# A change to a kernel

A Trainium2 kernel in Tile. Each change is traced through the code before it is run; then its result is given, and at the end why.

## The inputs

From the reference program:

~~~python
D_MODEL = 1024
BATCH = 1
SEQ = 512
DEPTH = 1
DEC_BATCH = 8
DEC_SEQ = 8
PAST_LEN = 1024
PAGE_SIZE = 128
CHUNK = 128
A_WIDTH = D_MODEL
A_GROUPS = 8
A_GDIM = A_WIDTH // A_GROUPS
N_HEADS = 16
HEAD_DIM = 64
N_KV_HEADS = 4
Q_PER_KV = N_HEADS // N_KV_HEADS
WINDOW = 128
N_BUCKETS = 32
MAX_DISTANCE = 128
D_FF = -(-8 * D_MODEL // (3 * 256)) * 256
DEEPNORM_ALPHA = (2 * DEPTH) ** 0.25
DEEPNORM_BETA = (8 * DEPTH) ** -0.25
LN_EPS = 1e-5
NEG_INF = -1e30
O_U = 0
O_V = O_U + A_WIDTH
O_Q = O_V + A_WIDTH
O_K = O_Q + N_HEADS * HEAD_DIM
O_VV = O_K + N_KV_HEADS * HEAD_DIM
O_G = O_VV + N_KV_HEADS * HEAD_DIM
IN_WIDTH = O_G + 2 * D_MODEL
kernel_name = "hybrid_gmlp_swa_sink_decoder_step"
_drawn_inputs = setup_inputs
def setup_inputs(seed: int = 0) -> dict:
    key = jax.random.key(seed)
    ks = jax.random.split(key, 24)
    f32 = jnp.float32
    nrm = lambda k, shp, sc: jax.random.normal(k, shp, f32) * sc
    return {
        "x_prompt": nrm(ks[0], (BATCH, SEQ, D_MODEL), 1.0),
        "x_sample": nrm(ks[1], (DEC_BATCH, DEC_SEQ, D_MODEL), 1.0),
        "cache_swa_k": nrm(ks[2], (DEPTH, DEC_BATCH, WINDOW, N_KV_HEADS, HEAD_DIM), 1.0),
        "cache_swa_v": nrm(ks[3], (DEPTH, DEC_BATCH, WINDOW, N_KV_HEADS, HEAD_DIM), 1.0),
        "rel_bias": nrm(ks[4], (N_BUCKETS, N_HEADS), 0.5),
        "w_in": nrm(ks[5], (DEPTH, D_MODEL, IN_WIDTH), D_MODEL ** -0.5),
        "ln_v_g": 1.0 + nrm(ks[6], (DEPTH, A_WIDTH), 0.05),
        "ln_v_b": nrm(ks[7], (DEPTH, A_WIDTH), 0.02),
        "w_s": nrm(ks[8], (DEPTH, A_GROUPS, CHUNK, CHUNK), CHUNK ** -0.5),
        "b_s": 1.0 + nrm(ks[9], (DEPTH, A_GROUPS, CHUNK), 0.1),
        "sinks": nrm(ks[10], (DEPTH, N_HEADS), 0.5),
        "w_pa": nrm(ks[11], (DEPTH, A_WIDTH, D_MODEL), A_WIDTH ** -0.5),
        "w_pb": nrm(ks[12], (DEPTH, N_HEADS * HEAD_DIM, D_MODEL), (N_HEADS * HEAD_DIM) ** -0.5),
        "w_o": nrm(ks[13], (DEPTH, D_MODEL, D_MODEL), DEEPNORM_BETA * D_MODEL ** -0.5),
        "ln1_g": 1.0 + nrm(ks[14], (DEPTH, D_MODEL), 0.05),
        "ln1_b": nrm(ks[15], (DEPTH, D_MODEL), 0.02),
        "w_gate": nrm(ks[16], (DEPTH, D_MODEL, D_FF), D_MODEL ** -0.5),
        "w_up": nrm(ks[17], (DEPTH, D_MODEL, D_FF), D_MODEL ** -0.5),
        "w_down": nrm(ks[18], (DEPTH, D_FF, D_MODEL), DEEPNORM_BETA * D_FF ** -0.5),
        "ln2_g": 1.0 + nrm(ks[19], (DEPTH, D_MODEL), 0.05),
        "ln2_b": nrm(ks[20], (DEPTH, D_MODEL), 0.02),
    }
def setup_inputs(seed=0):
    import zlib
    import numpy as np
    out = dict(_drawn_inputs(seed))
    spreads = {}
    factors = {'ln_v_b': 2.873,
     'b_s': 3.162,
     'sinks': 27.002,
     'ln1_b': 2.772,
     'ln2_b': 2.951,
     'rel_bias': 3.268}
    for name, (base, spread) in spreads.items():
        noise = np.random.default_rng([zlib.crc32(name.encode()), seed]).standard_normal(out[name].shape)
        drawn = base * np.exp(spread * noise) if base else spread * noise
        out[name] = __import__('jax').numpy.asarray(drawn.astype(out[name].dtype))
    for name, factor in factors.items():
        out[name] = (out[name] * factor).astype(out[name].dtype)
    return out
~~~

## The kernel

This version passes the check below. Parts that the changes do not touch are left out, as marked.

~~~python
import math
from contextlib import ExitStack
import numpy as np
import concourse.bacc as bacc
import concourse.bass as bass
import concourse.tile as tile
from concourse import mybir
from concourse.bass_utils import run_bass_kernel_spmd
F32 = mybir.dt.float32
F32R = mybir.dt.float32r
I32 = mybir.dt.int32
AF = mybir.ActivationFunctionType
ALU = mybir.AluOpType
AX = mybir.AxisListType
P = 128
D = 1024
KC = D // P
NP = 512
NS = 64
NT = NP + NS
HB = NT // 2
NB = NP // P
H = 16
HD = 64
G = 4
DB = 8
DS = 8
W = 128
SK = W + DS
DFF = 2816
FC = DFF // P
ALPHA = 2.0 ** 0.25
EPS = 1e-5
NEG = -1e30
NBKT = 32
NBIAS = W + DS * SK
def _bucket(n):
    n = np.maximum(np.asarray(n, np.int32), 0)
    half = NBKT // 2
    nf = np.maximum(n, 1).astype(np.float32)
    large = half + (
        np.log(nf / np.float32(half)) / np.float32(math.log(128 / half)) * np.float32(NBKT - half)
    ).astype(np.int32)
    return np.where(n < half, n, np.minimum(large, NBKT - 1))
def _bias_selector():
    sel = np.zeros((NBKT + 1, NBIAS), np.float32)
    i = np.arange(W)
    sel[_bucket(-i % W), i] = 1.0
    t = np.arange(DS)[:, None]
    j = np.arange(SK)[None, :]
    dist = (t + W - j).reshape(-1)
    ok = (dist >= 0) & (dist < W)
    col = W + np.arange(DS * SK)
    sel[_bucket(dist)[ok], col[ok]] = 1.0
    sel[NBKT, col[~ok]] = NEG
    return sel
FILLS = [tuple(x) for x in "q3 u0 k1 q4 q5 u1 q6 q7 u2 u3 u4 u5 u6 u7 g0 g1".split()]
FILLS = [(k, int(c)) for k, c in FILLS]
HALVES = ((0, 0, HB), (1, HB, NT))
EARLY = ((0, 0, 2 * P), (1, 2 * P, NT))
class Builder:
    def __init__(self, ctx, tc, I, O):
        self.tc, self.nc, self.I, self.O = tc, tc.nc, I, O
        pool = lambda name, bufs, **k: ctx.enter_context(tc.tile_pool(name=name, bufs=bufs, **k))
        self.pk = pool("pk", 1)
        self.px = pool("px", 1)
        self.pc = pool("pc", 22)
        self.pr = pool("pr", 5)
        self.ps_ = pool("psg", 2)
        self.praw = pool("praw", 3)
        self.phi = pool("phi", 4)
        self.plo = pool("plo", 4)
        self.pst = pool("pst", 4)
        self.pd = pool("pd", 1, space=bass.MemoryType.DRAM)
        self.unit_no, self.raws, self.pieces = 0, [], []
    def C(self, shape, dt, name):
        return self.pc.tile([P] + shape, dt, tag="c", name=name)
    def R(self, shape, dt, name):
        return self.pr.tile([P] + shape, dt, tag="r", name=name)
    def SG(self, name):
        return self.ps_.tile([P, NT], F32, tag="sg", name=name)
    def PS(self, name):
        return self.pp.tile([P, 2, 512], F32, tag="ps", name=name)
    def bank(self, name):
        return self.pb.tile([P, 512], F32, tag="b", name=name)
    def ST(self, n, name):
        return self.pst.tile([P, n], F32, tag=name, name=name)
    def split(self, hi, lo, src):
        self.nc.scalar.copy(out=hi, in_=src)
        return self.nc.vector.tensor_tensor(out=lo, in0=src, in1=hi.bitcast(F32), op=ALU.subtract)
    def fetch(self, n, parts=1):
        while len(self.raws) <= min(n, self.I["wall"].shape[0] - 1):
            i = len(self.raws)
            raw = self.praw.tile([P, 1024], F32, tag="raw", name=f"raw{i}")
            for w in range(parts):
                s = slice(w * 1024 // parts, (w + 1) * 1024 // parts)
                self.nc.sync.dma_start(out=raw[:, s], in_=self.I["wall"][i][:, s])
            self.raws.append(raw)
    def convert(self, n, parts=1, roomy=()):
        while len(self.pieces) <= min(n, self.I["wall"].shape[0] - 1):
            i = len(self.pieces)
            self.fetch(i + 2)
            if i in roomy:
                hi, lo = (self.C([1024], F32R, f"{x}{i}") for x in ("hi", "lo"))
            else:
                hi = self.phi.tile([P, 1024], F32R, tag="hi", name=f"hi{i}")
                lo = self.plo.tile([P, 1024], F32R, tag="lo", name=f"lo{i}")
            for w in range(parts):
                s = slice(w * 1024 // parts, (w + 1) * 1024 // parts)
                self.last_split = self.split(hi[:, s], lo[:, s], self.raws[i][:, s])
            self.pieces.append((hi, lo))
    def unit(self, a, parts=1, ahead=1):
        n = self.unit_no
        self.unit_no += 1
        self.convert(n + ahead, parts)
        f = lambda t: t.rearrange("p (a b) -> p a b", a=a)
        return tuple(f(t) for t in self.pieces[n])
    def mm(self, out, l, r, start, stop):
        self.last_mm = self.nc.tensor.matmul(out, l, r, start=start, stop=stop)
    def fm(self, ps, u, act, blocks=HALVES, ks=range(KC)):
        wh, wl = u
        for k in ks:
            xh, xl = act(k)
            for w, xs in ((wh, (xh, xl)), (wl, (xh,))):
                for b, t0, t1 in blocks:
                    for i, x in enumerate(xs):
                        self.mm(
                            ps[:, b, : t1 - t0], w[:, k, :], x[:, t0:t1],
                            k == 0 and w is wh and i == 0, k == KC - 1 and w is wl,
                        )
    def tm(self, out, act, wh, wl, t, first, last):
        xh, xl, xs = act
        if t < NB:
            s = slice(t * P, (t + 1) * P)
            self.mm(out, xh[:, s], wh, first, False)
            self.mm(out, xh[:, s], wl, False, False)
            self.mm(out, xl[:, s], wh, False, last)
        else:
            self.mm(out, xs, wh, first, False)
            self.mm(out, xs, wl, False, last)
    def rstd(self, mv, r, n):
        self.nc.gpsimd.tensor_scalar_add(r[:n], mv[:n, 1:2], EPS)
        self.nc.gpsimd.tensor_tensor(out=r[:n], in0=r[:n], in1=self.mhalf[:n], op=ALU.pow)
    def stats(self, st, z, n, half):
        if half == 0:
            st = self.pst.tile([P, 12], F32, tag="lnst", name="lnst", bufs=6)
        self.nc.vector.bn_stats(
            out=st[:n, 6 * half : 6 * half + 6], in_=z[:n, 512 * half : 512 * half + 512])
        return st
    def layer_norm(self, st, z, n, g, b):
        nc = self.nc
        mv = self.ST(2, "lnmv")
        r = self.ST(1, "lnr")
        nc.vector.bn_aggr(out=mv[:n], in_=st[:n].rearrange("p (a b) -> p a b", a=2))
        self.rstd(mv, r, n)
        nc.vector.scalar_tensor_tensor(
            out=z[:n], in0=z[:n], scalar=mv[:n, 0:1], in1=g[:n], op0=ALU.subtract, op1=ALU.mult)
        nc.vector.scalar_tensor_tensor(
            out=z[:n], in0=z[:n], scalar=r[:n], in1=b[:n], op0=ALU.mult, op1=ALU.add)
    def bcast(self, dst, src):
        self.nc.sync.dma_start(out=dst, in_=src.to_broadcast([P, src.shape[-1]]))
    def build(self):
        psum = lambda name, bufs: self.tc.tile_pool(
            name=name, bufs=bufs, space=bass.MemoryType.PSUM, reuse_waits="tile")
        with psum("pp0", 3) as self.pp, psum("pb0", 2) as self.pb:
            self.constants()
            self.projections_and_attention()
        with psum("pp", 4) as self.pp:
            self.sample_first()
            self.gmlp()
            self.merge()
            self.output_projection()
            self.ffn()
        with psum("pb", 8) as self.pb:
            self.ffn_down()
    def constants(self):
        nc = self.nc
        self.ident = self.pk.tile([P, P], F32, name="ident")
        ones = self.SG("ones")
        nc.gpsimd.memset(ones[:, :P], 1.0)
        nc.vector.memset(ones[:, P : P + 1], 1.0)
        nc.scalar.copy(out=ones[:, P + 1 : P + 2], in_=ones[:, P : P + 1])
        nc.gpsimd.affine_select(
            out=self.ident[:], in_=ones[:, :P], pattern=[[1, P]], compare_op=ALU.is_equal,
            fill=0.0, base=0, channel_multiplier=-1)
        self.mhalf = self.pk.tile([P, 1], F32, name="mhalf")
        nc.gpsimd.memset(self.mhalf[:], -0.5)
    def warm_up(self):
        z = self.C([512], mybir.dt.bfloat16, "zero")
        self.nc.vector.memset(z[:], 0.0)
        ps = self.bank("warm")
        for _ in range(10):
            self.mm(ps, z[:, :P], z[:], True, True)
    def load_x(self):
        nc, xT = self.nc, self.I["xT"]
        r = [self.C([2, NT], F32, f"xraw{i}") for i in range(4)]
        self.xraw = [r[k // 2][:, k % 2] for k in range(KC)]
        nc.sync.dma_start(out=r[0][:, 0], in_=xT[:, 0])
        self.fetch(0, parts=2)
        nc.sync.dma_start(out=r[0][:, 1], in_=xT[:, 1])
        self.bias_lookup()
        nc.sync.dma_start(out=r[1][:], in_=xT[:, 2:4])
        self.fetch(1)
        nc.sync.dma_start(out=r[2][:], in_=xT[:, 4:6])
        nc.sync.dma_start(out=r[3][:], in_=xT[:, 6:8])
        self.fetch(2)
    def xact(self, k):
        return self.X[:, k, :NT], self.X[:, k, NT:]
    def bias_lookup(self):
        nc = self.nc
        n1 = NBKT + 1
        self.rb = rb = self.pk.tile([P, H], F32, name="rb")
        self.bout = []
        self.sel = sel = [self.C([w], F32, f"bsel{w}") for w in (512, NBIAS - 512)]
        nc.gpsimd.memset(rb[:n1], 1.0)
        nc.sync.dma_start(out=rb[:NBKT], in_=self.I["rel_bias"])
        nc.sync.dma_start(out=sel[0][:n1], in_=self.I["bias_sel"][:, :512])
    def bias_products(self, part):
        nc = self.nc
        n1 = NBKT + 1
        sel = self.sel[part]
        w = sel.shape[1]
        out = self.C([w], F32, f"bout{part}")
        self.bout.append(out)
        for c in range(0, w, 512):
            o = self.bank(f"bias{part}_{c}")[:H, : min(512, w - c)]
            self.mm(o, self.rb[:n1], sel[:n1, c : min(c + 512, w)], True, True)
            nc.vector.tensor_copy(out=out[:H, c : min(c + 512, w)], in_=o)
    def bias_tables(self):
        nc = self.nc
        cd = self.pd.tile([H, W, W], F32, name="circ")
        out0 = self.bout[0]
        nc.sync.dma_start(out=cd, in_=out0[:H, :W].unsqueeze(1).to_broadcast([H, W, W]))
        self.Bsel = [self.C([8, P], F32, f"Bsel{i}") for i in range(2)]
        for i in range(2):
            src = bass.AP(cd.tensor, cd.offset + 8 * i * W * W, [[W - 1, P], [W * W, 8], [1, P]])
            nc.sync.dma_start(out=self.Bsel[i][:], in_=src)
    def sample_bias(self):
        nc = self.nc
        sd = self.pd.tile([H, DS * SK], F32, name="samp")
        out0, out1 = self.bout
        self.bias_s = self.misc[:, 768:904]
        nc.sync.dma_start(out=sd[:, : 512 - W], in_=out0[:H, W:])
        nc.sync.dma_start(out=sd[:, 512 - W :], in_=out1[:H])
        nc.sync.dma_start(out=self.bias_s, in_=sd.rearrange("h (t j) -> (h t) j", t=DS))
    def evac_k(self, ps, c):
        nc = self.nc
        self.kt += [self.C([2, NT], F32R, f"kt{2 * c + i}") for i in range(2)]
        for i in range(2):
            t = self.kt[2 * c + i]
            s = slice(64 * i, 64 * i + 64)
            f = lambda a: a.rearrange("p (b c) -> p b c", b=2)
            hi = f(t[s, 0])
            for o in range(2):
                oo = slice(64 * o, 64 * o + 64)
                nc.scalar.copy(out=f(t[oo, 0]), in_=ps[s, :, :HB])
            for o in range(2):
                oo = slice(64 * o, 64 * o + 64)
                nc.vector.tensor_tensor(
                    out=f(t[oo, 1]), in0=ps[s, :, :HB], in1=hi.bitcast(F32), op=ALU.subtract)
        nc.scalar.copy(out=self.kraw[:, c, :], in_=ps[:, 1, HB - 192 : HB])
    def evac_q(self, ps, c):
        nc = self.nc
        t = self.C([2, NT], F32R, f"qs{c}")
        self.qs[c] = t
        f = lambda a: a.rearrange("p (b c) -> p b c", b=2)
        for i in range(2):
            s = slice(64 * i, 64 * i + 64)
            o = slice(64 - 64 * i, 128 - 64 * i)
            nc.scalar.activation(out=f(t[s, i]), in_=ps[s, :, :HB], func=AF.Copy, scale=HD ** -0.5)
            nc.vector.scalar_tensor_tensor(
                out=f(t[o, i]), in0=ps[s, :, :HB], scalar=HD ** -0.5, in1=f(t[s, i]).bitcast(F32),
# ... lines 273 to 308 left out
    def new_rows(self, name, rows):
        o = self.O[name]
        for b in range(DB):
            self.nc.sync.dma_start(out=o[b, W - DS :], in_=rows[DS * b : DS * b + DS])
    def key_outputs(self):
        nc = self.nc
        kout = self.SG("kout")
        ps = self.PS("pskout")
        for c in range(2):
            nc.tensor.transpose(ps[:, 0, P * c : P * c + P], self.kraw[:, c, :P], self.ident[:])
            nc.tensor.transpose(ps[:NS, 0, 256 + P * c : 256 + P * c + P], self.kraw[:, c, P:], self.ident[:])
        nc.scalar.copy(out=kout[:, :256], in_=ps[:, 0, :256])
        nc.scalar.copy(out=kout[:NS, 256:512], in_=ps[:NS, 0, 256:512])
        nc.sync.dma_start(out=self.O["swa_k_prompt"], in_=kout[:, :256])
        self.new_rows("swa_k_sample", kout[:, 256:512])
# ... lines 324 to 349 left out
        sg = self.sinks[:, 4 * g : 4 * g + 4]
# ... lines 351 to 362 left out
    def attention_turn(self, g, n, pr):
# ... lines 364 to 368 left out
        pt = self.R([2, 512], F32R, f"pt{g}_{n}")
# ... lines 370 to 372 left out
        pc = self.R([2, 512], F32R, f"pc{g}_{n}")
# ... lines 374 to 379 left out
        return [(pc, n), (pt, n - 1)]
    def attention_values(self, g, n, parts):
        nc = self.nc
        po = self.bank(f"po{g}_{n}")
# ... lines 384 to 388 left out
        nc.scalar.copy(out=bot[:HD, :512], in_=po[HD:])
# ... lines 390 to 410 left out
    def sample_scores(self, kc):
        nc = self.nc
        S = self.C([DB, SK], F32, "samS")
# ... lines 414 to 445 left out
        ps = self.PS("pst")
# ... lines 447 to 476 left out
    def projections_and_attention(self):
        nc = self.nc
        self.X = self.px.tile([P, KC, 2 * NT], F32R, tag="x", name="X")
# ... lines 480 to 488 left out
        tiles = [self.PS(f"ps0_{c}") for c in range(2)]
# ... lines 490 to 519 left out
        for i, (g, n) in enumerate(blocks):
# ... lines 521 to 530 left out
            elif i + 1 < len(blocks):
                S = self.sample_scores(kc)
# ... lines 533 to 540 left out
    def sample_first(self):
        S, vc = self.sample
        turned = self.sample_turn(S)
        self.sample_rest = lambda: self.sample_values(vc, *turned)
    def run(self, gen):
        for _ in gen:
            pass
    def column_tile(self, kind, c):
        ps = self.PS(f"ps{kind}{c}")
        u = self.unit(KC)
        self.fm(ps, u, self.xact, ks=range(7))
        yield
        self.fm(ps, u, self.xact, ks=range(7, KC))
# ... lines 554 to 587 left out
    def gate(self, ps, j):
        if j % 2 == 0:
            self.T.append(self.C([2, NT], F32, f"T{j}"))
        return self.nc.scalar.activation(
            out=self.T[j // 2][:, j % 2].rearrange("p (b c) -> p b c", b=2), in_=ps[:, :, :HB],
            func=AF.Sigmoid)
    def gmlp(self):
        nc = self.nc
        lng = self.C([D], F32, "lnvg")
        lnb = self.C([D], F32, "lnvb")
        self.bcast(lng[:], self.I["ln_v_g"])
        self.bcast(lnb[:], self.I["ln_v_b"])
        ws = self.C([8, P], F32, "ws")
        nc.sync.dma_start(out=ws[:], in_=self.I["wsT"])
        nc.gpsimd.affine_select(
            out=ws[:], in_=ws[:], pattern=[[0, 8], [1, P]], compare_op=ALU.is_ge, fill=0.0, base=0,
            channel_multiplier=-1)
        bs = self.C([8, P], F32, "bs")
        self.bcast(bs.rearrange("p g t -> p (g t)"), self.I["b_s"])
        wd = self.C([8, NS], F32, "wd")
        nc.gpsimd.memset(wd[:NS], 0.0)
        for b in range(DB):
            nc.sync.dma_start(
                out=wd[DS * b : DS * b + DS, :, DS * b : DS * b + DS], in_=self.I["wsT"][:DS, :, :DS])
        nc.gpsimd.affine_select(
            out=wd[:NS], in_=wd[:NS], pattern=[[0, 8], [1, NS]], compare_op=ALU.is_ge, fill=0.0, base=0,
            channel_multiplier=-1)
        v = [self.R([D], F32, f"v{t}") for t in range(NB + 1)]
        st = [None] * (NB + 1)
        for half in range(2):
            s = slice(512 * half, 512 * half + 512)
            acc = self.accumulators(f"v{half}")
            for n in range(4):
                wh, wl = self.unit(2)
                for t in range(NB + 1):
                    for i in range(2):
                        k = 2 * n + i
                        self.tm(acc[t], (*self.xact(k), self.XS[:, k, :]), wh[:, i], wl[:, i], t, k == 0, k == KC - 1)
                if n == 0 and half == 0:
                    self.sample_rest()
            for t in range(NB):
                nc.scalar.activation(out=v[t][:, s], in_=acc[t], func=AF.Gelu_apprx_tanh)
                st[t] = self.stats(st[t], v[t], P, half)
            low = self.SG(f"vlow{half}")
            nc.scalar.copy(out=low[:NS, :512], in_=acc[NB][NS:])
            nc.vector.tensor_tensor(out=low[:NS, :512], in0=acc[NB][:NS], in1=low[:NS, :512], op=ALU.add)
            nc.scalar.activation(out=v[NB][:NS, s], in_=low[:NS, :512], func=AF.Gelu_apprx_tanh)
            st[NB] = self.stats(st[NB], v[NB], NS, half)
        with self.tc.issue_after(self.turned.ins):
            for t in self.u:
                nc.scalar.activation(out=t[:], in_=t[:], func=AF.Gelu_apprx_tanh)
        for t in range(NB + 1):
            n = P if t < NB else NS
            self.layer_norm(st[t], v[t], n, lng, lnb)
        nc.sync.dma_start(out=self.O["gmlp_v_sample"], in_=v[NB][:NS])
        self.v, self.ws, self.wd, self.bs = v, ws, wd, bs
    def accumulators(self, name):
        t = [self.PS(f"acc_{name}_{i}") for i in range(3)]
        return [t[i // 2][:, i % 2, :] for i in range(NB + 1)]
    def spatial_gate(self, g):
        nc = self.nc
        cs = slice(P * g, P * g + P)
        ps = self.PS(f"sgu{g}")
        for c in range(NB):
            self.mm(ps[:, 0, P * c : P * c + P], self.v[c][:, cs], self.ws[:, g], True, True)
        self.mm(ps[:, 1, :NS], self.v[NB][:NS, cs], self.wd[:NS, g], True, True)
        y = self.SG(f"ya{g}")
        f = lambda a: a.rearrange("p (c t) -> p c t", c=NB)
        nc.vector.tensor_tensor(
            out=f(y[:, :NP]), in0=f(ps[:, 0]), in1=self.bs[:, g].unsqueeze(1).to_broadcast([P, NB, P]),
            op=ALU.add)
        f = lambda a: a.rearrange("p (b t) -> p b t", b=DB)
        nc.vector.tensor_tensor(
            out=f(y[:, NP:]), in0=f(ps[:, 1, :NS]),
            in1=self.bs[:, g, :DS].unsqueeze(1).to_broadcast([P, DB, DS]), op=ALU.add)
        nc.vector.tensor_tensor(out=y[:], in0=y[:], in1=self.u[g // 2][:, g % 2], op=ALU.mult)
        t = self.C([2, NT], F32R, f"yA{g}")
        self.split(t[:, 0], t[:, 1], y[:])
        return t
    def merge(self):
        nc = self.nc
        half = lambda a: a.rearrange("p (b c) -> p b c", b=2)
        def gate(j, name, sg):
            ps = self.PS(f"ps{name}{j}")
            self.fm(ps, self.unit(KC), self.xact)
            return nc.scalar.activation(out=half(sg), in_=ps[:, :, :HB], func=AF.Sigmoid)
        def product(j, name, y):
            ps = self.PS(f"ps{name}{j}")
            self.fm(ps, self.unit(KC), lambda k: (y[k][:, 0], y[k][:, 1]))
            return ps
        yA = []
        for t in self.T:
            nc.scalar.activation(out=t[:], in_=t[:], func=AF.Sigmoid)
        for j in range(2, 8):
            ps = self.PS(f"psga{j}")
            self.fm(ps, self.unit(KC), self.xact)
            copied = self.gate(ps, j)
            if j == 2:
                self.key_outputs()
            for g in range(len(yA), min(8, max(0, 3 * j - 10))):
                yA.append(self.spatial_gate(g))
        T = [t[:, i] for t in self.T for i in range(2)]
        for j in range(8):
            ps = product(j, "pa", yA)
            with self.tc.issue_after(self.last_split.ins):
                nc.vector.tensor_tensor(out=half(T[j]), in0=ps[:, :, :HB], in1=half(T[j]), op=ALU.mult)
        with self.tc.issue_after(copied.ins):
            for n, src in (("swa_k_sample", "cache_k"), ("swa_v_sample", "cache_v")):
                nc.scalar.dma_start(out=self.O[n][:, : W - DS], in_=self.I[src][:, DS:])
        yB = []
        for j in range(8):
            t = self.C([2, NT], F32R, f"yBs{j}")
            self.split(t[:, 0], t[:, 1], self.yB[j // 2][:, j % 2])
            yB.append(t)
        self.m = []
        for j in range(8):
            sg = self.SG(f"gb{j}")
            gate(j, "gb", sg[:])
            ps = product(j, "pb", yB)
            nc.vector.tensor_tensor(out=half(sg[:]), in0=ps[:, :, :HB], in1=half(sg[:]), op=ALU.mult)
            nc.gpsimd.tensor_tensor(out=sg[:], in0=sg[:], in1=T[j], op=ALU.add)
            self.m.append(self.stacked(sg, f"m{j}"))
    def stacked(self, src, name):
        nc = self.nc
        t = self.C([2 * NT], F32R, name)
        nc.scalar.copy(out=t[:, :NT], in_=src[:])
        nc.vector.tensor_tensor(
            out=t[:, NT + NS :], in0=src[:, :NP], in1=t[:, :NP].bitcast(F32), op=ALU.subtract)
        nc.vector.tensor_tensor(
            out=t[:, NT : NT + NS], in0=src[:, NP:], in1=t[:, NP:NT].bitcast(F32), op=ALU.subtract)
        return t
    def tmact(self, t):
        return t[:, :NP], t[:, NT + NS :], t[:, NP : NP + 2 * NS]
    def residual(self, t, z, acc, s):
        nc = self.nc
        if t < NB:
            nc.vector.scalar_tensor_tensor(
                out=z[:, s], in0=z[:, s], scalar=ALPHA, in1=acc, op0=ALU.mult, op1=ALU.add)
        else:
            low = self.SG("low")
            nc.scalar.copy(out=low[:NS, :512], in_=acc[NS:])
            nc.vector.scalar_tensor_tensor(
                out=z[:NS, s], in0=z[:NS, s], scalar=ALPHA, in1=low[:NS, :512], op0=ALU.mult, op1=ALU.add)
            nc.vector.tensor_tensor(out=z[:NS, s], in0=z[:NS, s], in1=acc[:NS], op=ALU.add)
    def output_projection(self):
        nc = self.nc
        lng = self.C([D], F32, "ln1g")
        lnb = self.C([D], F32, "ln1b")
        self.bcast(lng[:], self.I["ln1_g"])
        self.bcast(lnb[:], self.I["ln1_b"])
        z = [self.R([D], F32, f"z{t}") for t in range(NB + 1)]
        for t in range(NB + 1):
            n = P if t < NB else NS
            nc.sync.dma_start(out=z[t][:n], in_=self.I["xtok"][t * P : t * P + n])
        self.x1T = self.px.tile([P, KC, 2 * NT], F32R, tag="x", name="x1T")
        acc = self.accumulators("o0")
        for n in range(4):
            wh, wl = self.unit(2, ahead=int(n < 3))
            for t in range(NB + 1):
                for i in range(2):
                    k = 2 * n + i
                    self.tm(acc[t], self.tmact(self.m[k]), wh[:, i], wl[:, i], t, k == 0, k == KC - 1)
        st = [None] * (NB + 1)
        rows = [P] * NB + [NS]
        for t in range(NB + 1):
            self.residual(t, z[t], acc[t], slice(0, 512))
            st[t] = self.stats(None, z[t], rows[t], 0)
        n = self.unit_no
        self.convert(n + 6, roomy=range(n, n + 4))
        us = [self.unit(2) for _ in range(4)]
        def turn(t, pt=None):
            n = rows[t]
            if pt is None:
                pt = self.PS(f"x1t{t}")
                pt = pt[:, 0], pt[:, 1]
            for k in range(KC):
                nc.tensor.transpose(
                    pt[k // 4][:, n * (k % 4) : n * (k % 4) + n], z[t][:n, P * k : P * k + P], self.ident[:n, :n])
            for c in range(2):
                src = pt[c][:, : 4 * n].rearrange("p (k t) -> p k t", k=4)
                hi = self.x1T[:, 4 * c : 4 * c + 4, t * P : t * P + n]
                lo = self.x1T[:, 4 * c : 4 * c + 4, NT + t * P : NT + t * P + n]
                self.split(hi, lo, src)
        order = (0, 1, 2, NB, 3)
        for i, t in enumerate(order):
            ps = self.PS(f"acc_o1_{t}")
            for k in range(KC):
                wh, wl = us[k // 2]
                self.tm(ps[:, 0], self.tmact(self.m[k]), wh[:, k % 2], wl[:, k % 2], t, k == 0, k == KC - 1)
            self.residual(t, z[t], ps[:, 0], slice(512, 1024))
            self.stats(st[t], z[t], rows[t], 1)
            self.layer_norm(st[t], z[t], rows[t], lng, lnb)
            if i in (2, 3):
                turn(order[i - 2])
        self.turn = turn
        self.x1 = z
    def ffn(self):
        nc = self.nc
        half = lambda a: a.rearrange("p (b c) -> p b c", b=2)
        act = lambda k: (self.x1T[:, k, :NT], self.x1T[:, k, NT:])
        self.h = []
        def finish(j, pg, pu):
            sg = self.SG(f"silu{j}")
            nc.scalar.activation(out=half(sg[:]), in_=pg[:, :, :HB], func=AF.Silu)
            nc.vector.tensor_tensor(out=half(sg[:]), in0=pu[:, :, :HB], in1=half(sg[:]), op=ALU.mult)
            self.h.append(self.stacked(sg, f"h{j}"))
        us = [self.unit(KC, ahead=0) for _ in range(4)]
        ps = [self.PS(f"ffn0_{i}") for i in range(4)]
        spare = [p[:, 1] for p in ps]
        turns = [(2, (spare[0], spare[3])), (NB, (spare[1][:, :256], spare[1][:, 256:])),
                 (3, (spare[0], spare[2]))]
        for i in range(4):
            self.fm(ps[i], us[i], act, blocks=EARLY[:1])
            if i < 3:
                self.turn(*turns[i])
        for i in range(4):
            self.fm(ps[i], us[i], act, blocks=EARLY[1:])
            if i % 2:
                sg = self.SG(f"silu{i // 2}")
                for b, t0, t1 in EARLY:
                    s = slice(t0, t1)
                    nc.scalar.activation(out=sg[:, s], in_=ps[i - 1][:, b, : t1 - t0], func=AF.Silu)
                    nc.vector.tensor_tensor(
                        out=sg[:, s], in0=ps[i][:, b, : t1 - t0], in1=sg[:, s], op=ALU.mult)
                self.h.append(self.stacked(sg, f"h{i // 2}"))
        for j in range(2, FC):
            pg = self.PS(f"psg{j}")
            self.fm(pg, self.unit(KC), act)
            pu = self.PS(f"psup{j}")
            self.fm(pu, self.unit(KC), act)
            finish(j, pg, pu)
    def ffn_down(self):
        nc = self.nc
        lng = self.px.tile([P, 2, D], F32, tag="x", name="ln2")
        self.bcast(lng[:, 0], self.I["ln2_g"])
        self.bcast(lng[:, 1], self.I["ln2_b"])
        nu = FC // 2
        banks = lambda name, n: [self.bank(f"{name}_{i}") for i in range(n)]
        acc = banks("d0", NB + 1)
        for n in range(nu):
            wh, wl = self.unit(2)
            for t in range(NB + 1):
                for i in range(2):
                    k = 2 * n + i
                    self.tm(acc[t], self.tmact(self.h[k]), wh[:, i], wl[:, i], t, k == 0, k == FC - 1)
        st = [None] * (NB + 1)
        rows = [P] * NB + [NS]
        for t in range(NB + 1):
            self.residual(t, self.x1[t], acc[t], slice(0, 512))
            st[t] = self.stats(None, self.x1[t], rows[t], 0)
        *acc, spare = banks("d1", NB + 2)
        t3 = [acc[NB - 1][:, :256], spare[:, :256]]
        last = 4
        for n in range(nu - last):
            wh, wl = self.unit(2)
            for t in range(NB + 1):
                for i in range(2):
                    k = 2 * n + i
                    act = self.tmact(self.h[k])
                    if t != NB - 1:
                        self.tm(acc[t], act, wh[:, i], wl[:, i], t, k == 0, False)
                        continue
                    for j in range(2):
                        c = slice(256 * j, 256 * j + 256)
                        self.tm(t3[j], act, wh[:, i, c], wl[:, i, c], t, k == 0, False)
        us = [self.unit(2) for _ in range(last)]
        def rest(t, out, c):
            for k in range(2 * (nu - last), FC):
                wh, wl = us[k // 2 - (nu - last)]
                self.tm(out, self.tmact(self.h[k]), wh[:, k % 2, c], wl[:, k % 2, c], t,
                        False, k == FC - 1)
        for t in (NB, 0, 1, 2):
            rest(t, acc[t], slice(0, 512))
            self.residual(t, self.x1[t], acc[t], slice(512, 1024))
            n = rows[t]
            self.stats(st[t], self.x1[t], n, 1)
            self.layer_norm(st[t], self.x1[t], n, lng[:, 0], lng[:, 1])
            dst = self.O["y_prompt"][t * P : t * P + n] if t < NB else self.O["y_sample"]
            nc.sync.dma_start(out=dst, in_=self.x1[t][:n])
        t, z = NB - 1, self.x1[NB - 1]
        s3 = self.pk.tile([P, 18], F32, name="lnst3")
        nc.vector.tensor_copy(out=s3[:, :6], in_=st[t][:, :6])
        for i in range(2):
            c = slice(256 * i, 256 * i + 256)
            rest(t, t3[i], c)
            zc = slice(512 + 256 * i, 768 + 256 * i)
            self.residual(t, z, t3[i], zc)
            nc.vector.bn_stats(out=s3[:, 6 * i + 6 : 6 * i + 12], in_=z[:, zc])
        self.last_norm(s3, z, lng[:, 0], lng[:, 1], self.O["y_prompt"][t * P :])
    def last_norm(self, st, z, g, b, dst):
# ... lines 878 to 882 left out
        self.rstd(mv, r, P)
        for c, queue in ((slice(0, 416), nc.scalar), (slice(416, 832), nc.sync)):
            nc.vector.scalar_tensor_tensor(
                out=z[:, c], in0=z[:, c], scalar=mv[:, 0:1], in1=g[:, c], op0=ALU.subtract, op1=ALU.mult)
            nc.vector.scalar_tensor_tensor(
                out=z[:, c], in0=z[:, c], scalar=r[:], in1=b[:, c], op0=ALU.mult, op1=ALU.add)
            sent = queue.dma_start(out=dst[:, c], in_=z[:, c])
        c = slice(832, D)
        nc.gpsimd.tensor_scalar(
            out=q[:], in0=mv[:, 0:1], scalar1=r[:], scalar2=-1.0, op0=ALU.mult, op1=ALU.mult)
        nc.scalar.activation(out=z[:, c], in_=z[:, c], func=AF.Identity, bias=q[:], scale=r[:])
        nc.gpsimd.tensor_tensor(out=z[:, c], in0=z[:, c], in1=g[:, c], op=ALU.mult)
        nc.gpsimd.tensor_tensor(out=z[:, c], in0=z[:, c], in1=b[:, c], op=ALU.add)
        with self.tc.issue_after(sent.ins):
            nc.sync.dma_start(out=dst[:, c], in_=z[:, c])
def _weights(w_in, w_pa, w_pb, w_o, w_gate, w_up, w_down):
    units = []
    def fm(w):
        units.append(w.reshape(KC, P, P).transpose(1, 0, 2).reshape(P, 1024))
    def tm(w):
        n = w.shape[1]
        a = 1024 // n
        w = w.reshape(-1, a, P, n).transpose(0, 2, 1, 3)
        units.extend(w.reshape(-1, P, 1024))
    o_v, o_q, o_k, o_av, o_g = 1024, 2048, 3072, 3328, 3584
    col = lambda o, c: w_in[:, o + P * c : o + P * c + P]
    tm(np.concatenate([col(o_k, 0), col(o_q, 0)], 1))
    fm(col(o_q, 1))
    tm(w_in[:, o_av:o_g])
    fm(col(o_q, 2))
    start = {"q": o_q, "k": o_k, "u": 0, "g": o_g}
    for kind, c in FILLS:
        fm(col(start[kind], c))
    for i in range(2):
        tm(w_in[:, o_v + 512 * i : o_v + 512 * i + 512])
    for j in range(2, 8):
        fm(col(o_g, j))
    for j in range(8):
        fm(w_pa[:, P * j : P * j + P])
    for j in range(8):
        fm(col(o_g + D, j))
        fm(w_pb[:, P * j : P * j + P])
    for i in range(2):
        tm(w_o[:, 512 * i : 512 * i + 512])
    for j in range(FC):
        fm(w_gate[:, P * j : P * j + P])
        fm(w_up[:, P * j : P * j + P])
    for i in range(2):
        tm(w_down[:, 512 * i : 512 * i + 512])
    return np.stack(units)
_OUTS = {
    "y_prompt": ((NP, D), (1, NP, D)),
    "y_sample": ((NS, D), (DB, DS, D)),
    "swa_k_prompt": ((W, G * HD), (1, 1, W, G, HD)),
    "swa_v_prompt": ((W, G * HD), (1, 1, W, G, HD)),
    "swa_k_sample": ((DB, W, G * HD), (1, DB, W, G, HD)),
    "swa_v_sample": ((DB, W, G * HD), (1, DB, W, G, HD)),
    "gmlp_v_sample": ((NS, D), (1, DB, DS, D)),
}
def layouts(x_prompt, x_sample, cache_swa_k, cache_swa_v, rel_bias, w_in, ln_v_g, ln_v_b, w_s, b_s, sinks,
            w_pa, w_pb, w_o, ln1_g, ln1_b, w_gate, w_up, w_down, ln2_g, ln2_b):
    x = np.concatenate([x_prompt.reshape(NP, D), x_sample.reshape(NS, D)], 0)
    ck = cache_swa_k[0]
    a = {
        "xT": x.T.reshape(KC, P, NT).transpose(1, 0, 2),
        "xtok": x,
        "wall": _weights(w_in[0], w_pa[0], w_pb[0], w_o[0], w_gate[0], w_up[0], w_down[0]),
        "kcT": ck.reshape(2, 4, W, G, HD).transpose(0, 4, 1, 3, 2).reshape(P, 4, G, W),
        "vcT": cache_swa_v[0].reshape(DB, W, G * HD).transpose(1, 0, 2),
        "cache_k": ck.reshape(DB, W, G * HD),
        "cache_v": cache_swa_v[0].reshape(DB, W, G * HD),
        "rel_bias": rel_bias,
        "bias_sel": _bias_selector(),
        "wsT": w_s[0].transpose(2, 0, 1),
        "b_s": b_s[0].reshape(1, 8 * P),
        "sinks": sinks[0].reshape(1, H),
        "sinks_p": np.repeat(sinks[0], DS).reshape(P, 1),
    }
    for n, v in (("ln_v_g", ln_v_g), ("ln_v_b", ln_v_b), ("ln1_g", ln1_g), ("ln1_b", ln1_b),
                 ("ln2_g", ln2_g), ("ln2_b", ln2_b)):
        a[n] = v[0].reshape(1, D)
    return {k: np.ascontiguousarray(v) for k, v in a.items()}
def program(arrays):
    nc = bacc.Bacc("TRN2", target_bir_lowering=False, num_devices=1)
    I = {
        n: nc.dram_tensor(f"in_{n}_dram", v.shape, mybir.dt.from_np(v.dtype), kind="ExternalInput").ap()
        for n, v in arrays.items()
    }
    O = {
        n: nc.dram_tensor(f"out_{n}_dram", s, F32, kind="ExternalOutput").ap()
        for n, (s, _) in _OUTS.items()
    }
    with tile.TileContext(nc) as tc, ExitStack() as ctx:
        Builder(ctx, tc, I, O).build()
    return nc
def kernel(**inputs):
    arrays = layouts(**{k: np.asarray(v) for k, v in inputs.items()})
    nc = program(arrays)
    r = run_bass_kernel_spmd(nc, [{f"in_{n}_dram": v for n, v in arrays.items()}], core_ids=[0])
    return tuple(r.results[0][f"out_{n}_dram"].reshape(s) for n, (_, s) in _OUTS.items())
~~~

## The check

Each version is built for the chip and then run in the instruction-level simulator with its race detector on. The run must end, and the outputs must be finite and agree with the reference within bounds. A version can fail by a data race, a semaphore race, a deadlock, NaN or inf, wrong values, a read of memory that it has not written, or a refusal by the build. The simulator fills memory that was never written with NaN and refuses most reads of bytes that still belong to an earlier tile. Tile gives a tile its slot at its first write; tiles of one tag take their slots in the order in which the code first writes them, while other ready work may be reordered; a deadlock over slots is found when the kernel is built.

## Change 1, to the kernel above

~~~diff
--- before.py
+++ after.py
@@ -66,7 +66,8 @@
         self.px = pool("px", 1)
         self.pc = pool("pc", 22)
         self.pr = pool("pr", 5)
-        self.ps_ = pool("psg", 2)
+        self.ps_ = pool("psg", 4)
+        self.pt = pool("pt", 2)
         self.praw = pool("praw", 3)
         self.phi = pool("phi", 4)
         self.plo = pool("plo", 4)
@@ -115,8 +116,48 @@
         self.convert(n + ahead, parts)
         f = lambda t: t.rearrange("p (a b) -> p a b", a=a)
         return tuple(f(t) for t in self.pieces[n])
-    def mm(self, out, l, r, start, stop):
-        self.last_mm = self.nc.tensor.matmul(out, l, r, start=start, stop=stop)
+    def weight_group(self):
+        nc = self.nc
+        n = self.unit_no
+        self.unit_no += 2
+        self.fetch(n + 2)
+        q = lambda t, i: t[:, 512 * i : 512 * i + 512]
+        a, b = self.raws[n], self.raws[n + 1]
+        self.pieces += [None, None]
+        t = self.pt.tile([P, 1536], F32, tag="t", name=f"t{n}")
+        ops = {}
+        def parts(src, *names):
+            w = 512 * len(names)
+            k = len(ops)
+            hi = self.phi.tile([P, 1024], F32R, tag="hi", name=f"ghi{n}_{k}")
+            lo = self.plo.tile([P, 1024], F32R, tag="lo", name=f"glo{n}_{k}")
+            self.last_split = self.split(hi[:, :w], lo[:, :w], src[:, :w])
+            for i, x in enumerate(names):
+                ops[x] = tuple(q(y, i).rearrange("p (c m) -> p c m", c=4) for y in (hi, lo))
+        sub = lambda e, out, x, y: e.tensor_tensor(out=out, in0=x, in1=y, op=ALU.subtract)
+        sub(nc.vector, q(t, 0), q(b, 0), q(a, 1))
+        sub(nc.vector, q(a, 1), q(a, 1), q(a, 0))
+        sub(nc.gpsimd, q(t, 1), q(b, 0), q(a, 1))
+        yield ops
+        parts(a, "B11", "T1")
+        yield ops
+        sub(nc.gpsimd, q(t, 2), q(b, 1), q(t, 1))
+        parts(t, "T3", "T2")
+        yield ops
+        parts(b, "B22", "B21")
+        yield ops
+        parts(t[:, 1024:], "T4")
+        yield ops
+    def product(self, out, w, act, first, last):
+        wh, wl = w
+        for c in range(4):
+            xh, xl = act(c)
+            on = {} if first else {"skip_group_check": True}
+            self.mm(out, wh[:, c], xh, first and c == 0, False, **on)
+            self.mm(out, wh[:, c], xl, False, False, **on)
+            self.mm(out, wl[:, c], xh, False, last and c == 3, **on)
+    def mm(self, out, l, r, start, stop, **more):
+        self.last_mm = self.nc.tensor.matmul(out, l, r, start=start, stop=stop, **more)
     def fm(self, ps, u, act, blocks=HALVES, ks=range(KC)):
         wh, wl = u
         for k in ks:
@@ -125,7 +166,7 @@
                 for b, t0, t1 in blocks:
                     for i, x in enumerate(xs):
                         self.mm(
-                            ps[:, b, : t1 - t0], w[:, k, :], x[:, t0:t1],
+                            (ps[b] if isinstance(ps, list) else ps[:, b])[:, : t1 - t0], w[:, k, :], x[:, t0:t1],
                             k == 0 and w is wh and i == 0, k == KC - 1 and w is wl,
                         )
     def tm(self, out, act, wh, wl, t, first, last):
@@ -170,8 +211,8 @@
             self.gmlp()
             self.merge()
             self.output_projection()
+        with psum("pb", 8) as self.pb:
             self.ffn()
-        with psum("pb", 8) as self.pb:
             self.ffn_down()
     def constants(self):
         nc = self.nc
@@ -740,6 +781,7 @@
             n = P if t < NB else NS
             nc.sync.dma_start(out=z[t][:n], in_=self.I["xtok"][t * P : t * P + n])
         self.x1T = self.px.tile([P, KC, 2 * NT], F32R, tag="x", name="x1T")
+        self.x1raw = [[self.C([4 * HB], F32, f"x1raw{a}{c}") for c in range(2)] for a in range(2)]
         acc = self.accumulators("o0")
         for n in range(4):
             wh, wl = self.unit(2, ahead=int(n < 3))
@@ -765,6 +807,12 @@
                     pt[k // 4][:, n * (k % 4) : n * (k % 4) + n], z[t][:n, P * k : P * k + P], self.ident[:n, :n])
             for c in range(2):
                 src = pt[c][:, : 4 * n].rearrange("p (k t) -> p k t", k=4)
+                for a in range(2):
+                    t0, t1 = max(t * P, a * HB), min(t * P + n, a * HB + HB)
+                    if t0 < t1:
+                        nc.scalar.copy(
+                            out=self.x1raw[a][c].rearrange("p (k t) -> p k t", k=4)[:, :, t0 - a * HB : t1 - a * HB],
+                            in_=src[:, :, t0 - t * P : t1 - t * P])
                 hi = self.x1T[:, 4 * c : 4 * c + 4, t * P : t * P + n]
                 lo = self.x1T[:, 4 * c : 4 * c + 4, NT + t * P : NT + t * P + n]
                 self.split(hi, lo, src)
@@ -783,17 +831,13 @@
         self.x1 = z
     def ffn(self):
         nc = self.nc
-        half = lambda a: a.rearrange("p (b c) -> p b c", b=2)
-        act = lambda k: (self.x1T[:, k, :NT], self.x1T[:, k, NT:])
+        x1T = self.x1T
+        act = lambda k: (x1T[:, k, :NT], x1T[:, k, NT:])
         self.h = []
-        def finish(j, pg, pu):
-            sg = self.SG(f"silu{j}")
-            nc.scalar.activation(out=half(sg[:]), in_=pg[:, :, :HB], func=AF.Silu)
-            nc.vector.tensor_tensor(out=half(sg[:]), in0=pu[:, :, :HB], in1=half(sg[:]), op=ALU.mult)
-            self.h.append(self.stacked(sg, f"h{j}"))
+        self.hraw = [self.C([2, NT], F32, "hraw0")]
         us = [self.unit(KC, ahead=0) for _ in range(4)]
-        ps = [self.PS(f"ffn0_{i}") for i in range(4)]
-        spare = [p[:, 1] for p in ps]
+        ps = [[self.bank(f"ffn0_{i}_{b}") for b in range(2)] for i in range(4)]
+        spare = [p[1] for p in ps]
         turns = [(2, (spare[0], spare[3])), (NB, (spare[1][:, :256], spare[1][:, 256:])),
                  (3, (spare[0], spare[2]))]
         for i in range(4):
@@ -806,16 +850,84 @@
                 sg = self.SG(f"silu{i // 2}")
                 for b, t0, t1 in EARLY:
                     s = slice(t0, t1)
-                    nc.scalar.activation(out=sg[:, s], in_=ps[i - 1][:, b, : t1 - t0], func=AF.Silu)
+                    nc.scalar.activation(out=sg[:, s], in_=ps[i - 1][b][:, : t1 - t0], func=AF.Silu)
                     nc.vector.tensor_tensor(
-                        out=sg[:, s], in0=ps[i][:, b, : t1 - t0], in1=sg[:, s], op=ALU.mult)
-                self.h.append(self.stacked(sg, f"h{i // 2}"))
+                        out=self.hraw[0][:, i // 2, s], in0=ps[i][b][:, : t1 - t0], in1=sg[:, s], op=ALU.mult)
+        S = self.combinations()
+        left = {
+            "B11": lambda c: (x1T[:, c, :HB], x1T[:, c, NT : NT + HB]),
+            "B21": lambda c: (x1T[:, 4 + c, :HB], x1T[:, 4 + c, NT : NT + HB]),
+            "T4": lambda c: (x1T[:, 4 + c, HB:NT], x1T[:, 4 + c, NT + HB :]),
+        }
+        for x, (hi, lo) in zip(("T1", "T2", "T3", "B22"), S):
+            left[x] = lambda c, hi=hi, lo=lo: (hi[:, c], lo[:, c])
+        nxt = self.weight_group()
+        for _ in nxt:
+            pass
+        ops = _
         for j in range(2, FC):
-            pg = self.PS(f"psg{j}")
-            self.fm(pg, self.unit(KC), act)
-            pu = self.PS(f"psup{j}")
-            self.fm(pu, self.unit(KC), act)
-            finish(j, pg, pu)
+            w = ops
+            prep = self.weight_group() if j + 1 < FC else iter(())
+            ops = self.ffn_group(j, w, left, prep)
+            if j >= FC - 2:
+                self.stack_h(3)
+    def combinations(self):
+        nc = self.nc
+        (a11, a12), (a21, a22) = self.x1raw
+        tt = lambda e, out, x, y, op: e.tensor_tensor(out=out, in0=x, in1=y, op=op)
+        tt(nc.vector, a22, a21, a22, ALU.add)
+        tt(nc.gpsimd, a21, a11, a21, ALU.subtract)
+        tt(nc.vector, a11, a22, a11, ALU.subtract)
+        tt(nc.vector, a12, a12, a11, ALU.subtract)
+        out = []
+        for i, src in ((0, a22), (1, a11), (3, a12), (2, a21)):
+            hi, lo = (self.C([4, HB], F32R, f"S{i}{x}") for x in "hl")
+            f = lambda t: t.rearrange("p c t -> p (c t)")
+            self.split(f(hi), f(lo), src)
+            out.append((i, (hi, lo)))
+        return [x for _, x in sorted(out, key=lambda o: o[0])]
+    def ffn_group(self, j, w, left, prep):
+        nc = self.nc
+        x, y, z = (self.bank(f"{n}{j}")[:, :HB] for n in "xyz")
+        g, u = self.SG(f"g{j}"), self.SG(f"u{j}")
+        lo, hi = slice(0, HB), slice(HB, NT)
+        ops = None
+        step = lambda: next(prep, None)
+        go = lambda out, n, first, last: self.product(out, w[n], left[n], first, last)
+        add = lambda t, s, ps: nc.vector.tensor_tensor(out=t[:, s], in0=ps, in1=t[:, s], op=ALU.add)
+        silu = lambda s, src: nc.scalar.activation(out=g[:, s], in_=src, func=AF.Silu)
+        go(x, "B11", True, True)
+        nc.scalar.copy(out=g[:, lo], in_=x)
+        go(z, "T1", True, True)
+        nc.scalar.copy(out=u[:, hi], in_=z)
+        ops = step()
+        go(x, "T2", False, True)
+        nc.scalar.copy(out=u[:, lo], in_=x)
+        step()
+        go(z, "B22", False, True)
+        add(u, lo, z)
+        go(x, "T3", False, True)
+        add(u, hi, x)
+        step()
+        go(y, "B21", True, True)
+        add(g, lo, y)
+        silu(lo, g[:, lo])
+        step()
+        go(x, "T4", False, True)
+        silu(hi, x)
+        step()
+        if j % 2 == 0:
+            if j + 2 < FC:
+                self.hraw.append(self.C([2, NT], F32, f"hraw{j}"))
+            else:
+                t = self.pt.tile([P, 1536], F32, tag="t", name=f"hraw{j}")
+                self.hraw.append(t[:, : 2 * NT].rearrange("p (a b) -> p a b", a=2))
+        nc.vector.tensor_tensor(out=self.hraw[-1][:, j % 2], in0=u[:], in1=g[:], op=ALU.mult)
+        return ops
+    def stack_h(self, n):
+        while len(self.h) < min(n, FC):
+            j = len(self.h)
+            self.h.append(self.stacked(self.hraw[j // 2][:, j % 2], f"h{j}"))
     def ffn_down(self):
         nc = self.nc
         lng = self.px.tile([P, 2, D], F32, tag="x", name="ln2")
@@ -826,6 +938,7 @@
         acc = banks("d0", NB + 1)
         for n in range(nu):
             wh, wl = self.unit(2)
+            self.stack_h(2 * n + 6)
             for t in range(NB + 1):
                 for i in range(2):
                     k = 2 * n + i
@@ -899,6 +1012,10 @@
     units = []
     def fm(w):
         units.append(w.reshape(KC, P, P).transpose(1, 0, 2).reshape(P, 1024))
+    def pair(w1, w2):
+        b = [w.reshape(2, KC // 2, P, P).transpose(0, 2, 1, 3).reshape(2, P, 512) for w in (w1, w2)]
+        units.append(np.concatenate([b[0][0], b[1][0]], 1))
+        units.append(np.concatenate([b[1][1], b[0][1]], 1))
     def tm(w):
         n = w.shape[1]
         a = 1024 // n
@@ -925,8 +1042,12 @@
     for i in range(2):
         tm(w_o[:, 512 * i : 512 * i + 512])
     for j in range(FC):
-        fm(w_gate[:, P * j : P * j + P])
-        fm(w_up[:, P * j : P * j + P])
+        g, u = (w[:, P * j : P * j + P] for w in (w_gate, w_up))
+        if j < 2:
+            fm(g)
+            fm(u)
+        else:
+            pair(g, u)
     for i in range(2):
         tm(w_down[:, 512 * i : 512 * i + 512])
     return np.stack(units)
@@ -963,7 +1084,7 @@
         a[n] = v[0].reshape(1, D)
     return {k: np.ascontiguousarray(v) for k, v in a.items()}
 def program(arrays):
-    nc = bacc.Bacc("TRN2", target_bir_lowering=False, num_devices=1)
+    nc = bacc.Bacc("TRN2", target_bir_lowering=False, num_devices=1, dynamic_dma_scratch_size=1024)
     I = {
         n: nc.dram_tensor(f"in_{n}_dram", v.shape, mybir.dt.from_np(v.dtype), kind="ExternalInput").ap()
         for n, v in arrays.items()
~~~

### Trace

1. The diff, hunk by hunk.
- `psg` goes from 2 to 4 bufs. New pool `pt` has 2 bufs.
- New `weight_group`, `product`, and `mm` with `**more`.
- `fm` accepts a list of banks.
- `ffn` moves from pool `pp` to `pb` (8 banks).
- `x1raw` adds four `C([4*HB])` tiles, written in `turn`.
- `ffn` is rewritten with `hraw`, `combinations`, `ffn_group` and `stack_h`.
- `ffn_down` gains `self.stack_h(2 * n + 6)`.
- `_weights` gains `pair` for j >= 2.
- `dynamic_dma_scratch_size=1024` is passed to the build.

2. Do the weight combinations match the host layout? `pair(g, u)` gives unit a = [G1, U1] and unit b = [U2, G2], where 1 and 2 are the contraction halves.
- `q(t,0)` = U2-U1 = T3, written before `q(a,1)` changes.
- `q(a,1)` = U1-G1 = T1.
- `q(t,1)` = U2-T1 = T2.
- `q(t,2)` = G2-T2, the negated T4.
- `parts(b, "B22", "B21")` names U2 and G2.
- Each 512 block is 4 chunks of 128, in the order of `reshape(2, KC // 2, P, P)`.
The names agree with the data.

3. Are the activations right? Row index a is the token half and c is the contraction half.
- `a22` = A21+A22 = S1.
- `a21` = A11-A21 = S3.
- `a11` = S1-A11 = S2.
- `a12` = A12-S2 = S4.
The statements use old values in the right order: `a21` is read by the first and overwritten by the second, and `a11` is read by the second before the third. Sorting by i gives S1, S2, S3, S4, zipped to T1, T2, T3, B22. The lambdas bind `hi=hi, lo=lo`, so there is no late binding.

4. Does `ffn_group` recombine them?
- x = A11·G1, copied to g lo.
- z = S1·T1, copied to u hi.
- x += S2·T2, copied to u lo.
- z += S4·U2. Then u lo = P1+P6+P5+P3, the up result for the low tokens.
- x += S3·T3. Then u hi = P5+P1+P6+P7, the up result for the high tokens.
- y = A12·G2. g lo = P1+P2.
- x += A22·(-T4). g hi = P1+P6+P7-P4.
All four blocks are the standard Winograd results. The rounding growth comes from fp32 sums with hi/lo splits, and is small.

5. Is the PSUM accumulation sound when a group continues after a stop and a read? x, y and z are separate banks. Only `first and c == 0` starts. The PSUM page of the Trainium skill says the stop flag has no effect, that other engines' accesses do not change the bits, and that a synchronised read of a partial sum is allowed. Columns 0..287 had their bits set by the first product, so later ones add. The next PE write to x must wait for the copy that reads x, a dependency Tile tracks on the same tile. `skip_group_check` is passed on every continuing matmul. Each vector op takes one PSUM input. This closes.

6. Is every byte of `x1raw` written? HB = 288. Token tiles 0 and 1 fill a=0 columns 0..255. Tile 2 (256..383) gives 0/256..287 and 1/0..95. Tile 3 gives 1/96..223, and the sample tile (512..575) gives 1/224..287. All columns are covered for both c, and all five turns precede `combinations`.

7. Does the early part work on banks? `ps` is 4 lists of 2 banks = 8. `spare = p[1]`. Turns use spare 0/3, 1, then 0/2, before `EARLY[1:]` starts those banks with start=True. Block 1 is 320 columns, within 512. Then x, y and z reuse 8 slots; each bank's last reader sits inside its own group, so reuse is always possible. `pp` closes before `pb` opens, after turns 0 and 1 took `PS` tiles.

8. Unit bookkeeping. With n the first o1 unit, `convert(n + 6)` makes pieces up to n+6. The fourth early unit converts n+7, so len(pieces) = n+8 = `unit_no`. `weight_group` then appends two `None`s per group and stays aligned: 20 groups, 40 units, as `_weights` emits. Raws: n, n+1, n+2 fit 3 slots. The next group fetches n+3 and n+4 after all readers of n and n+1 were traced, since five `step()` calls exhaust five yields. `ops` is one dict filled in place. For j=21 the prep is `iter(())`, giving None.

9. Can `phi`/`plo` (4 slots) deadlock? During group j the four tiles (B11,T1), (T3,T2), (B22,B21) and (T4) are live.
- Step 2 needs one: B11 and T1 are both done.
- Step 3 comes after T2 and T3.
- Step 4 comes after B22 and B21.
- Step 5 comes after T4.
Each has its freed slot in earlier code.

10. Pool `pt`: t for group 20 and t for group 21 fill both slots. `hraw20` then takes group 20's slot, whose splits were finished during j=19. It stays until h21, and no later t is needed. No cycle.

11. Tag "c" with 22 slots.
- Output projection: 8 m + 2 ln + 8 roomy + 2 `x1raw` = 20, and with tile 2's turn at most 22.
- Then m, ln and roomy die. 4 `x1raw` + `hraw0` + 8 S = 13.
- At j=20: 8 S + 10 hraw (j=0..18) + 3 h = 21. h3 makes 22.
- After S: with k h tiles, k + 10 - floor(k/2), so 20 at k=20, where all c-held hraw are gone. h20 and h21 read the `pt` tile and bring it to 22.
The last slot is used exactly, never exceeded. `stack_h(2n+6)` runs ahead of the reads of h[2n] and h[2n+1].

12. SBUF total, in bytes per partition:
- pc 22·4608 = 101376
- pr 20480
- px 36864
- psg 4·2304 = 9216
- pt 2·6144 = 12288
- praw 12288
- phi and plo 32768
The sum is 225280. Against about 228,200 (a little under 229376-1024) this leaves about 2,900 for `pk` and `pst`. Before, the sum was 208384 against about 212,800, leaving about 4,400. The printed members are ident 512, mhalf 32, rb 64, s3 96, lnmv 128, lnr 128 and lnst 384, about 1344. `XS` (4096) or `misc` (at least 3616) in `pk` would have broken the old bound, so they are elsewhere. `kraw` (1536) could still be there, giving 2880, which fits. Some allocations are in lines left out; the rest is not guessed. Nothing printed overflows.

13. Is a 1024-byte scratch enough? The SBUF page of the Trainium skill describes this reserve as the software-DGE descriptor ring. Every printed DMA is issued by `nc.sync` or `nc.scalar`, so nothing printed uses that ring.

14. Operand legality. GpSimd ops touch only `raw`, `t` and `x1raw`, all SBUF. PSUM copies go to ScalarE. `hraw` slices given to `stacked` are [P, NT]. The local `product` in `merge` shadows nothing, since the method is reached through self. `self.pt` and the argument `pt` in `turn` are distinct. `ln2` in `px` waits for the last x1T reader, which is traced earlier.

15. Weighing: no fault was found. The riskiest new access is the continued accumulation into x after reads, closed by `first and c == 0` and separate banks. The residual risk is the tight SBUF total with unseen small tiles, and the exactly full "c" tag. The forecast is a pass.

Verdict before the run: it passes the check (chance of passing: 84 in 100).

### Result

The version passed the check. It also gave the right result on a Trainium2 chip.

## Why change 1 passed

A near version deadlocked:

~~~text
DeadlockException: Deadlock detected!
Tile h21_8237 (needed by I-8238, InstTensorCopy from kernel.py::753) is waiting for a slot of tag 'c' of pool 'pc' (bufs=22); all of that tag's slots are held by h0_7761, h10_8023, h11_8027, h12_8065, h13_8069, h14_8107, h15_8111, h16_8149, h17_8153, h18_8191, h19_8195, h1_7765, h20_8233, h2_7769, h3_7893, h4_7897, h5_7901, h6_7939, h7_7943, h8_7981, h9_7985, hraw20_7759.
Tile hi126_8443 (needed by I-8445, InstTensorCopy from kernel.py::90) is waiting for a slot of tag 'hi' of pool 'phi' (bufs=4); all of that tag's slots are held by hi122_8271, hi123_8305, hi124_8363, hi125_8403.
[cut]
~~~

From that version to this one:

~~~diff
--- before.py
+++ after.py
@@ -153,9 +153,10 @@
         for c in range(4):
             xh, xl = act(c)
-            self.mm(out, wh[:, c], xh, first and c == 0, False)
-            self.mm(out, wh[:, c], xl, False, False)
-            self.mm(out, wl[:, c], xh, False, last and c == 3)
-    def mm(self, out, l, r, start, stop):
-        self.last_mm = self.nc.tensor.matmul(out, l, r, start=start, stop=stop)
+            on = {} if first else {"skip_group_check": True}
+            self.mm(out, wh[:, c], xh, first and c == 0, False, **on)
+            self.mm(out, wh[:, c], xl, False, False, **on)
+            self.mm(out, wl[:, c], xh, False, last and c == 3, **on)
+    def mm(self, out, l, r, start, stop, **more):
+        self.last_mm = self.nc.tensor.matmul(out, l, r, start=start, stop=stop, **more)
     def fm(self, ps, u, act, blocks=HALVES, ks=range(KC)):
         wh, wl = u
@@ -854,5 +855,4 @@
                         out=self.hraw[0][:, i // 2, s], in0=ps[i][b][:, : t1 - t0], in1=sg[:, s], op=ALU.mult)
         S = self.combinations()
-        h = lambda c: (x1T[:, c, :HB], x1T[:, c, NT : NT + HB])
         left = {
             "B11": lambda c: (x1T[:, c, :HB], x1T[:, c, NT : NT + HB]),
@@ -918,5 +918,9 @@
         step()
         if j % 2 == 0:
-            self.hraw.append(self.C([2, NT], F32, f"hraw{j}"))
+            if j + 2 < FC:
+                self.hraw.append(self.C([2, NT], F32, f"hraw{j}"))
+            else:
+                t = self.pt.tile([P, 1536], F32, tag="t", name=f"hraw{j}")
+                self.hraw.append(t[:, : 2 * NT].rearrange("p (a b) -> p a b", a=2))
         nc.vector.tensor_tensor(out=self.hraw[-1][:, j % 2], in0=u[:], in1=g[:], op=ALU.mult)
         return ops
~~~

The easiest place to break is tag `c` of `pc`, with 22 slots. `ffn_down` reads every `h` again for its second column half, so all 22 `h` tiles must be resident at once. `h21` is stacked from `self.hraw[j // 2][:, j % 2]`, that is, from `hraw20`.

In the near version, `self.hraw.append(self.C([2, NT], F32, f"hraw{j}"))` ran for j=20 too. Its message lists 22 holders: `h0` to `h20` (21 tiles) and `hraw20`. `h21` needs a slot, yet its first write must read `hraw20`, which cannot be released before that read.

The branch `if j + 2 < FC` is false at j=20, so the tile becomes `self.pt.tile([P, 1536], F32, tag="t", name=f"hraw{j}")`. It takes the `pt` slot of group 20's weight scratch, whose splits were issued during j=19. `h21` then gets the 22nd `c` slot.

The `hi126` wait is likely a consequence: down-projection matmuls are blocked, so the weight slots stay held. The rule, one slot per live tile with release after its last access (for `hraw20`, that read), comes from the language and the message.

The combination algebra and the continued PSUM sums (`first and c == 0`) also hold.

The trace in hindsight. The forecast was right. Steps 10 and 11 decided it: `hraw20` lives in `pt`, and `h21` fills the 22nd slot.

Step 11 has one false count. It says "8 S + 10 hraw (j=0..18) + 3 h = 21. h3 makes 22." `hraw0` is released once `h0` and `h1` are stacked, so after `h2` the total is 8 + 9 + 3 = 20, and `h3` makes 21. A full moment is at `h21`.

Steps 12 and 13 rested partly on left-out lines. The build settles the space doubt. The chip run gave the right result with the 1024-byte scratch.

To carry over. When a change stages raw results in the tag that later holds their final copies, count that tag at the last copy: finals already made, the source still to be read, and the new tile must fit together.
